# A change to a kernel

A Trainium2 kernel in raw Bass. Each change is traced through the code before it is run; then its result is given, and at the end why.

## The inputs

From the reference program:

~~~python
D_MODEL = 2048
BATCH = 1
SEQ = 256
DEPTH = 1
MEM_LEN = 256
EPS = 1e-6
POOL_WINDOWS = (2, 4, 8, 16)
POOL_GROUP_DIM = D_MODEL // 8
POOL_DIM = POOL_GROUP_DIM * len(POOL_WINDOWS)
HGRN_DK = 128
HGRN_DV = 128
HGRN_HEADS = D_MODEL // 256
HGRN_DIM = HGRN_HEADS * HGRN_DK
MIX_DIM = POOL_DIM + HGRN_DIM
IN_DIM = POOL_DIM + 4 * HGRN_DIM
CHUNK = 64
XATTN_HEADS = 4
XATTN_HEAD_DIM = D_MODEL // XATTN_HEADS
N_GROUPS = 4
EXPERTS_PER_GROUP = 4
N_EXPERTS = N_GROUPS * EXPERTS_PER_GROUP
TOP_K_INNER = 2
D_EXPERT = D_MODEL // 4
DEPTH_2 = 2
MIX_A = D_MODEL
MIX_B = D_MODEL
MIX = MIX_A + MIX_B
H_A = 8
DV_A = MIX_A // H_A
DK_A = DV_A // 2
QK_A = H_A * DK_A
H_B = 8
DB = MIX_B // H_B
CONV_W = 4
LRU_C = 8.0
SEG_SIZES = [2 * QK_A, MIX_A, MIX_A, MIX_A, H_A, H_A, MIX_B, MIX_B]
SPLIT_AT = [int(s) for s in np.cumsum(SEG_SIZES)[:-1]]
N_IN = int(sum(SEG_SIZES))
_drawn_inputs = setup_inputs
def setup_inputs(seed=0):
    out = dict(first_inputs(seed))
    for name, value in second_inputs(seed + 1).items():
        if name != "x":
            out[name + "_2"] = value
    return out
def setup_inputs(seed=0):
    import zlib
    import numpy as np
    out = dict(_drawn_inputs(seed))
    spreads = {}
    factors = {'norm_xattn': 3.342,
     'norm_mem': 5.196,
     'norm_ffn': 2.679,
     'i_bias_2': 49.152,
     'head_norm_g_2': 4.895,
     'b_a_2': 64.0,
     'b_x_2': 38.924,
     'final_g_2': 8.478}
    for name, (base, spread) in spreads.items():
        noise = np.random.default_rng([zlib.crc32(name.encode()), seed]).standard_normal(out[name].shape)
        drawn = base * np.exp(spread * noise) if base else spread * noise
        out[name] = __import__('jax').numpy.asarray(drawn.astype(out[name].dtype))
    for name, factor in factors.items():
        out[name] = (out[name] * factor).astype(out[name].dtype)
    return out
~~~

## The kernel

This version passes the check below. Parts that the changes do not touch are left out, as marked.

~~~python
from contextlib import ExitStack
import concourse.bass as bass
from concourse import mybir
ALU = mybir.AluOpType
ACT = mybir.ActivationFunctionType
AX = mybir.AxisListType
F32 = mybir.dt.float32
F32R = mybir.dt.float32r
I32 = mybir.dt.int32
U8 = mybir.dt.uint8
P = 128
S = 256
TT = S // P
D = 2048
KT = D // P
EPS = 1e-6
COLS = 512
HEADS = 8
DK = 128
XHEADS = 4
XD = D // XHEADS
GROUPS = 4
PER_GROUP = 4
EXPERTS = GROUPS * PER_GROUP
# ... lines 25 to 29 left out
CHUNKS = 4
HALVES = 2 * CHUNKS
HSLOTS = 4
RAW_FREE = HALVES
# ... lines 34 to 39 left out
        self.eng, self.sem, self.n = eng, sem, 0
# ... lines 41 to 44 left out
    def wait(self):
        self.eng.wait_ge(self.sem, self.n)
def vec_table():
    rows, tiles, at = {}, [], 0
    def put(name, n):
        nonlocal at
        rows[name] = (len(tiles), at)
# ... lines 52 to 56 left out
    at = 0
    for l in range(LAYERS):
# ... lines 59 to 61 left out
        at = 0
# ... lines 63 to 65 left out
        at = 0
    return rows, tiles
def program(nc, t, out):
    with ExitStack() as ctx:
        def sb(name, shape, dt=F32):
            return ctx.enter_context(nc.sbuf_tensor(name, shape, dt))
        def sem(name):
            return ctx.enter_context(nc.semaphore(name))
        raw = sb("raw", [P, CHUNKS, 4, COLS])
        w_hi = sb("w_hi", [P, HSLOTS, 2, COLS], F32R)
        w_lo = sb("w_lo", [P, HSLOTS, 2, COLS], F32R)
# ... lines 77 to 82 left out
        SC = sb("scratch", [P, 13584])
# ... lines 84 to 86 left out
        pick_r = w_few[:].rearrange("p w c -> p (w c)")[:, 0:TT * S].rearrange("p (t c) -> p t c", t=TT)
# ... lines 88 to 90 left out
        def few_rows(k, parts):
            at = P * (k // 4) + 8 * (k % 4)
# ... lines 93 to 100 left out
        pairs = ctx.enter_context(nc.psum_tensor("pairs", [P, 2, TT, COLS], F32))
        misc = ctx.enter_context(nc.psum_tensor("misc", [P, 4, 512], F32))
# ... lines 103 to 107 left out
        def tiny(n):
            at = small_at[0]
# ... lines 110 to 114 left out
        rstd = tiny(4).rearrange("p (e t) -> p e t", t=TT)
# ... lines 116 to 127 left out
        comb = tiny(TT * GROUPS * (PER_GROUP + 1)).rearrange("p (t g e) -> p t g e", t=TT, g=GROUPS)
# ... lines 129 to 144 left out
        rt_l = tiny(40).rearrange("p (t c) -> p t c", t=TT)
        rt_rank = tiny(4)
        rt_m, rt_m2, rt_m3, rt_dm, rt_w, rt_w1, rt_w2, rt_pg = (tiny(2) for _ in range(8))
# ... lines 148 to 153 stand in the diff
                n *= s
            ap = SC[:, at:at + n]
            if len(shape) == 2:
                return ap.rearrange("p (a b) -> p a b", a=shape[0])
            if len(shape) == 3:
                return ap.rearrange("p (a b c) -> p a b c", a=shape[0], b=shape[1])
            return ap
# ... lines 161 to 174 left out
        X = xf[:, 2048:4096].rearrange("p (h t) -> p h t", h=HEADS)
# ... lines 176 to 191 left out
        x_rows = rounded("x_rows_high", 8208, [P, TT, KT, P])
        x_rows_lo = rounded("x_rows_low", 2048, [P, TT, KT, P])
# ... lines 194 to 198 left out
        gain_b = sc(6160, D)
# ... lines 200 to 208 left out
        rank_row = sc(12976, 16)
        start_f = sc(12996, GROUPS)
        start_i = SC[:, 13000:13000 + GROUPS].bitcast(I32)
        sorted_at = sc(13004, TT)
        win_hi = rounded("win_high", 8320, [P, KT, P])
        win_lo = rounded("win_low", 8320 + KT * P, [P, KT, P])
        crowded = SC[:, 12994:12995].bitcast(I32)
        fullest = sc(12995, 1)
        qm = sc(0, HEADS, S)
        km = sc(2048, HEADS, S)
        XP = sc(4096, 4, S + CONV_W - 1)
# ... lines 220 to 238 left out
        last = [sc(at, TT, COLS) for at in (0, 4096, 5136, 6160)]
# ... lines 240 to 246 left out
        landed = [sem(f"landed{i}") for i in range(CHUNKS)]
        hi_done = sem("hi_done")
        lo_done = sem("lo_done")
        used = sem("used")
        pair_read = [sem(f"pair_read{i}") for i in range(2)]
        act_s = sem("act_s")
        dve_s = sem("dve_s")
# ... lines 254 to 308 left out
        att_o = sem("att_o")
# ... lines 310 to 312 left out
        x_rows_ok = sem("x_rows_ok")
        rt_mm = sem("rt_mm")
        rt_x = sem("rt_x")
        rt_e = sem("rt_e")
        comb_ok = sem("comb_ok")
        slots_in = sem("slots_in")
        group_ok = sem("group_ok")
        rank_mm = sem("rank_mm")
        crowd_ok = sem("crowd_ok")
        part_hi = sem("part_hi")
        part_lo = sem("part_lo")
        x_rows_low_ok = sem("x_rows_low_ok")
        pick_ok = sem("pick_ok")
        picked = sem("picked")
        pick_hi = sem("pick_hi")
        pick_lo = sem("pick_lo")
# ... lines 329 to 338 left out
        gain_in = sem("gain_in")
# ... lines 340 to 385 left out
        decay_rows = sem("decay_rows")
        inv_ok = sem("inv_ok")
# ... lines 388 to 393 stand in the diff
            eng.wait_ge(pair_read[u % 2], u // 2 + PAIR_FREE + 1)
        def finished(eng, h):
            eng.wait_ge(used, h + HALF_FREE)
# ... lines 397 to 399 left out
        for l in (None, 0, 1):
            for name in (("norm_mix", "norm_xattn", "norm_mem", "norm_ffn", "pool_scale", "lb0", "lb1",
# ... lines 402 to 404 left out
                tile, at = rows_at[name]
# ... lines 406 to 409 left out
        def row_source(name):
# ... lines 411 to 417 left out
            src = {"qk_conv": "qk_conv_2", "lru_conv": "lru_conv_w_2", "norm": "norm_g_2",
# ... lines 419 to 423 left out
        def col(name, n=0):
            tile, at = rows_at[name]
            return vecs[:, tile, at + n:at + n + 1]
        def cols(name, n):
            tile, at = rows_at[name]
            return vecs[:, tile, at:at + n]
        at_u, at_h, U, H = 0, 0, {}, {}
# ... lines 431 to 435 left out
        for name, n in (("u", 2), ("f", 2), ("q", 2), ("i", 2), ("g", 2), ("mk", 4), ("mv", 4),
                        ("wout", 4), ("wq", 4), ("wo", 4), ("moe", 48)):
            stage(name, n)
        UNITS_G = 3 * PER_GROUP
        E0 = 2 * PER_GROUP
        def moe_u(g, i):
# ... lines 442 to 447 stand in the diff
            for name, n in (("lru", 8), ("qk", 4), ("wb", 4), ("voz", 12), ("wa", 4 + l)):
                stage(f"{name}{l}", n)
# ... lines 450 to 454 left out
        w_down = t["w_down"][0].rearrange("e (c p) n -> p e c n", p=P)
# ... lines 456 to 459 left out
        def _(sp):
            def chunk(c, count, src):
                sp.wait_ge(hi_done, count)
                sp.wait_ge(lo_done, count)
                sp.dma_start(raw[:, c:c + 1] if len(src.shape) == 4 else raw[:, c], src).then_inc(landed[c], 16)
# ... lines 465 to 478 left out
            for name, (tile, at, n) in ROW_LOADS.items():
                if name != "norm_mix":
                    sp.dma_start(row_stage[at:at + n, tile, :], row_source(name)).then_inc(in_rows, 16)
# ... lines 482 to 504 left out
            for j in range(XHEADS):
                units(H["wq"] + j * HALVES, 1, wq, j * COLS)
                for i in range(2):
                    sp.wait_ge(kv_out[i], 16 * XHEADS)
                if j == 0:
                    sp.wait_ge(pw_mm, 1)
                if j >= 2:
                    sp.wait_ge(att_o, j - 1)
                sp.dma_start(kh[:, j % 2], kT_dram[j]).then_inc(kv_in[j % 2], 16)
                sp.dma_start(vh[:, j % 2], v_dram[j]).then_inc(kv_in[j % 2], 16)
            units(H["wo"], 2, wo, 0)
            sp.wait_ge(att_o, XHEADS)
# ... lines 517 to 535 stand in the diff
                sp.dma_start(w_if, w_in2[l][:, :, IG2:IG2 + 16]).then_inc(wif_in, 16)
                for j in range(4):
                    units(H[f"lru{l}"] + 2 * j * HALVES, 1, w_in2[l], XB2 + j * COLS)
                    for c in range(CHUNKS):
# ... lines 540 to 560 left out
                for j in range(4):
# ... lines 562 to 564 left out
                    sp.dma_start(Dm[:, :, 0:S], both.to_broadcast([P, 2, S])).then_inc(decay_rows, 16)
                    sp.dma_start(Dm[:, :, S:S + P], both[:, :, P:S].to_broadcast([P, 2, P])).then_inc(decay_rows, 16)
                    for r, first in enumerate((V2, O2, ZA2)):
                        units(H[f"voz{l}"] + (3 * j + r) * HALVES, 1, w_in2[l], first + j * COLS)
                if l == LAYERS - 1:
                    sp.wait_ge(bc_mm, 4 * LAYERS)
                    sp.dma_start(gain_e, t["final_g_2"].rearrange("(a d) -> a d", a=1)
                                 .to_broadcast([P, D])).then_inc(gain_in, 16)
# ... lines 573 to 576 left out
            for T in range(TT):
                for c in (0, 2, 1, 3):
# ... lines 579 to 582 left out
                    sp.dma_start(result[:, T, c * COLS:(c + 1) * COLS], last[c][:, T, :]).then_inc(stored, 16)
            sp.wait_ge(stored, 16 * 4 * TT)
        @block.tensor
        def _(pe):
            nc.tensor.sem_inc(used, HALF_FREE)
# ... lines 588 to 603 left out
            def mm_features(r, hi, lo, k, s, q, last):
                for f in range(4):
# ... lines 606 to 609 left out
                    nc.tensor.matmul(o, w_hi[:, s, q, fs], lo[:, k, :], start=False, stop=False,
                                     skip_group_check=True)
                    m = nc.tensor.matmul(o, w_lo[:, s, q, fs], hi[:, k, :], start=False, stop=last,
                                         skip_group_check=True)
# ... lines 614 to 822 left out
            last = XHEADS - 1
# ... lines 824 to 828 left out
            def route_lo(k):
                for T in range(TT):
                    m = nc.tensor.matmul(pairs[:, 0, 0, T * 40:T * 40 + 20], b_lo[:, k, T * P:(T + 1) * P],
                                         w_rout[:, 0, k, :], start=False, stop=k == KT - 1,
                                         skip_group_check=True)
# ... lines 834 to 872 left out
            def ranks():
                pe.wait_ge(group_ok, 1)
# ... lines 875 to 902 stand in the diff
                    return mm_tokens(r, hi, lo, k, s, q, last, tiles=tiles)
                def mm_window(r, hi, lo, k, s, q, last):
                    for T in range(tiles):
                        o = pairs[:, r, T, :]
                        h, l = (z[:, k, T * P:(T + 1) * P] for z in ((hi, lo) if T else (win_hi, win_lo)))
                        nc.tensor.matmul(o, h, w_hi[:, s, q, :], start=k == 0, stop=False)
# ... lines 909 to 911 left out
                def turn_pick(g):
                    pe.wait_ge(comb_ok, 1)
                    pe.wait_ge(pick_ok, g + 1)
                    pe.wait_ge(pick_lo, 4 + g)
                    if g:
                        pe.wait_ge(hid_lo, PER_GROUP * g)
                    for s in range(tiles):
                        for T in range(TT):
                            nc.tensor.matmul(misc[:, 0, s * (PER_GROUP + 1):(s + 1) * (PER_GROUP + 1)],
                                             pick[:, T, s * P:(s + 1) * P], comb[:, T, g, :],
                                             start=T == 0, stop=T == TT - 1)
                    for s in range(tiles):
                        for T in range(TT):
                            m = nc.tensor.transpose(misc[:, 1, s * S + T * P:s * S + (T + 1) * P],
                                                    pick[:, T, s * P:(s + 1) * P], ident[:])
                    m.then_inc(place_mm, 1)
                def turn_hidden(g, i):
                    pe.wait_ge(hid_ok, PER_GROUP * g + i + 1)
# ... lines 930 to 932 left out
                    else:
                        pe.wait_ge(hid_lo, PER_GROUP * g + i)
# ... lines 935 to 940 left out
                def spread_y(g, n):
# ... lines 942 to 945 left out
                    for T in range(TT):
                        for s in range(tiles):
                            at = place[:, s, T * P:(T + 1) * P]
# ... lines 949 to 952 left out
                for g in range(GROUPS):
                    for i in range(PER_GROUP):
                        for r in range(2):
                            n = 2 * i + r
                            hooks, need = {}, {}
                            if n == 0:
                                need = {0: (pick_lo, 4 + g)}
                                if g == 0:
                                    need = {2 * c: (pick_lo, c + 1) for c in range(4)}
                                if g:
                                    hooks[3] = lambda: spread_y(g - 1, 3)
                                    hooks[6] = lambda: turn_pick(g)
                                else:
# ... lines 966 to 972 stand in the diff
                                 need=need, hooks=hooks)
                    for n in range(4):
# ... lines 975 to 980 left out
                        if g == GROUPS - 1 and n:
                            hooks[7] = lambda: turn_sum(4, n - 1, "moe")
                        unit(pc(moe_u(g, E0 + n)), moe_h(g, E0 + n), n % 2, mm_slots, b_hi, b_lo,
                             need=need, hooks=hooks)
                unit(pc(U["lru0"]), H["lru0"], 0, mm_features, a_hi, a_lo, need=ready(4),
                     hooks={1: lambda: spread_y(GROUPS - 1, 3), 3: lambda: turn_sum(4, 3, "moe")})
# ... lines 987 to 994 stand in the diff
                experts(TT)
            with pe.Else():
# ... lines 997 to 1116 left out
        def _(pool):
# ... lines 1118 to 1141 left out
            for j in range(2):
# ... lines 1143 to 1145 left out
                for gg in range(2):
                    wdw = POOL_WINDOWS[2 * j + gg]
                    uu = u_sb[:, 2 * gg:2 * gg + 2, :]
                    src, dst, s = uu, win_a, 1
                    while s < wdw:
# ... lines 1151 to 1154 left out
                        src, dst, s = dst, (win_b if dst is win_a else win_a), 2 * s
# ... lines 1156 to 1165 left out
            for l in range(2, LEVELS):
# ... lines 1167 to 1171 left out
                g.tensor_tensor(Xv[:, :, 0, :], av[:, :, 0, B - 1:B].to_broadcast([P, n, B]),
                                av[:, :, 0, :], ALU.subtract).then_inc(sub_p, 1)
                pool.wait_ge(lvl_exp, l)
                g.tensor_tensor(Xv[:, :, 0, :], Xv[:, :, 0, :], kv[:, :, 0, :],
                                ALU.mult).then_inc(mul_p, 1)
            pool.wait_ge(o_ss, 1)
# ... lines 1178 to 1183 stand in the diff
            for l in range(LAYERS):
                if l:
# ... lines 1186 to 1197 left out
        def _(act):
            a = nc.scalar
            step = Steps(act, act_s)
            act.dma_start(row_stage[0:16, 0, :], row_source("norm_mix")).then_inc(in_gain, 16)
# ... lines 1202 to 1215 stand in the diff
            def read(ins, u):
                ins.then_inc(pair_read[u % 2], 1)
            def done(u_name, n, h=None):
                finished(act, H[u_name] + (n + 1) * HALVES)
            def squares_of(src, j, event=None, to=sq_part):
# ... lines 1221 to 1311 left out
            def stage_kv(n):
# ... lines 1313 to 1319 left out
                src = bank4(u) if n < 4 else pairs[:, u % 2]
# ... lines 1321 to 1419 left out
            def hidden_hi(g, i):
                act.wait_ge(hid_mm, PER_GROUP * g + i + 1)
                a.activation(b_hi[:, 4 * i:4 * i + 4, :].rearrange("p k t -> p (k t)"),
                             misc[:, 0:2].rearrange("p b c -> p (b c)"), ACT.Copy).then_inc(hid_hi, 1)
            def window_hi(g):
                act.wait_ge(comb_ok, 1)
                act.wait_ge(pick_hi, 4)
                act.wait_ge(picked, 4)
                finished(act, moe_h(g - 1, E0))
                first = nc.values_load(start_i[0:1, g:g + 1], engines=[act.engine], min_val=0, max_val=P)
                a.activation(win_hi[:], a_hi[:, :, bass.ds(first, P)].bitcast(F32), ACT.Copy)\
                 .then_inc(pick_hi, 1)
            def gathered_hi(c):
                act.wait_ge(picked, c + 1)
                for k in range(4):
                    m = a.activation(a_hi[:, 4 * c + k, :],
                                     misc[:, gather_bank(c) + k // 2, (k % 2) * S:(k % 2 + 1) * S],
                                     ACT.Identity, scale=ffn_gain[:, 4 * c + k:4 * c + k + 1])
                m.then_inc(pick_hi, 1)
# ... lines 1439 to 1444 left out
            def y_copy(g, n):
# ... lines 1446 to 1448 left out
                a.activation(y_hi_r[:], pairs[:, n % 2], ACT.Copy).then_inc(y_hi_ok, 1)
            run(2)
            act.wait_ge(rt_x, 1)
# ... lines 1452 to 1457 stand in the diff
                for i in range(PER_GROUP):
                    if i == 0:
# ... lines 1460 to 1471 stand in the diff
                for n in range(4):
                    if n == 0:
# ... lines 1474 to 1483 left out
            def lru_unit(l, m_):
# ... lines 1485 to 1494 left out
                def x_low(T):
                    if T == 0:
                        act.wait_ge(var_ok, 4)
                        act.wait_ge(x_added, 4 * (GROUPS - 1) + 3)
# ... lines 1499 to 1508 left out
                def x_top():
                    act.wait_ge(x_added, 4 * GROUPS)
# ... lines 1511 to 1688 left out
            def tile_scale(T):
                act.wait_ge(rstd_ok, 8 + T)
                act.wait_ge(last_g, 4 + T)
                for c in range(2, 4):
                    a.activation(last[c][:, T, :], last[c][:, T, :], ACT.Identity,
                                 scale=rstd[:, (7 + T) % 2, T:T + 1]).then_inc(last_a, 1)
# ... lines 1695 to 1698 left out
        def _(dve):
            v = nc.vector
            step = Steps(dve, dve_s)
            v.sem_inc(hi_done, RAW_FREE)
            v.sem_inc(lo_done, RAW_FREE)
# ... lines 1704 to 1716 stand in the diff
                dve.wait_ge(n_hi, n + 1)
                for k in range(4):
                    m = v.scalar_tensor_tensor(
                        dst_lo[:, 4 * c + k, :], misc[:, turn_bank(n) + k // 2, (k % 2) * S:(k % 2 + 1) * S],
                        col(gain, 4 * c + k), dst_hi[:, 4 * c + k, :].bitcast(F32), ALU.mult, ALU.subtract)
                m.then_inc(n_lo, 1)
            def variance(event):
# ... lines 1724 to 1726 left out
                v.tensor_scalar(var, var, 1.0 / D, EPS, ALU.mult, ALU.add).then_inc(var_ok, 1)
# ... lines 1728 to 1734 left out
            def windows():
# ... lines 1736 to 1740 left out
                v.reciprocal(inv[:, :, 0:16], inv[:, :, 0:16]).then_inc(inv_ok, 1)
# ... lines 1742 to 1746 left out
            def rows_copy():
                dve.wait_ge(rows_t, 2)
                for i, n in enumerate(row_tiles):
                    first = 0 if i else 16
# ... lines 1751 to 1760 left out
            def lam_more():
                dve.wait_ge(lam_a, 1)
                v.tensor_scalar(lam_t[2], lam_t[1], 1.0, None, ALU.add).then_inc(lam_d, 1)
            def lam_end():
# ... lines 1765 to 1767 left out
                step(v.tensor_scalar(y_, y_, -1.0, None, ALU.add)); step.wait()
                dve.wait_ge(lb_sig, 1)
                step(v.tensor_scalar(t4, y_, 0.0, None, ALU.is_equal)); step.wait()
                step(v.tensor_tensor(y_, y_, t4, ALU.add)); step.wait()
                step(v.reciprocal(y_, y_)); step.wait()
# ... lines 1773 to 1790 left out
            def by_row_x(dst, name, j):
                u = U[name] + j
                finished(dve, H[name] + (j + 1) * HALVES)
                src = pairs[:, u % 2].rearrange("p t c -> p (t c)").rearrange("p (f t) -> p f t", f=4)
# ... lines 1795 to 1939 left out
            def add_unit(name, j):
# ... lines 1941 to 1943 left out
                v.tensor_tensor(xs, pairs[:, u % 2], xs, ALU.add).then_inc(pair_read[u % 2], 1)
# ... lines 1945 to 1957 left out
            def few_low():
                dve.wait_ge(few_hi, 1)
                v.tensor_tensor(w_rout[:, 1], w_rt, w_rout[:, 0].bitcast(F32), ALU.subtract)                 .then_inc(few_lo, 1)
# ... lines 1961 to 1986 left out
            def by_row_low(j):
                dve.wait_ge(x_rows_ok, j + 1)
                for T in range(TT):
                    part = slice(32 * j, 32 * j + 32)
                    m = v.tensor_tensor(x_rows_lo[:, T, :, part],
                                        x[:, T, j * COLS:(j + 1) * COLS].rearrange("p (f k) -> p k f", k=KT),
                                        x_rows[:, T, :, part].bitcast(F32), ALU.subtract)
                m.then_inc(x_rows_low_ok, 1)
            for j in range(3):
                run(3); add_unit("wo", j); run(2); split_lo(3, j, b_hi, b_lo, "norm_ffn"); run(2)
                by_row_low(j); run(1)
# ... lines 1998 to 2003 stand in the diff
            add_unit("wo", 3)
            for k in range(4):
# ... lines 2006 to 2009 left out
                m = v.scalar_tensor_tensor(
                    b_lo[:, 12 + k, :], misc[:, turn_bank(15) + k // 2, (k % 2) * S:(k % 2 + 1) * S],
                    col("norm_ffn", 12 + k), b_hi[:, 12 + k, :].bitcast(F32), ALU.mult, ALU.subtract)
# ... lines 2013 to 2019 stand in the diff
            def b4(ap):
                return ap.to_broadcast([P, TT, 4])
            b4_rank = rt_rank.unsqueeze(1).to_broadcast([P, TT, 4])
            gl, el = rt_l[:, :, 0:4], rt_l[:, :, 4:20]
            rs = rstd[:, 1, :].unsqueeze(2)
            def first_max(dst, src, m):
                s1(v.tensor_tensor(dst, src, b4(m.unsqueeze(2)), ALU.is_equal))
                s1(v.tensor_tensor(dst, dst, b4_rank, ALU.mult))
# ... lines 2028 to 2041 stand in the diff
                s1(v.tensor_tensor(rt_t, b4_rank, b4(rt_m2.unsqueeze(2)), ALU.is_lt))
                v.tensor_tensor(rt_below, rt_t[:, 0, :], rt_t[:, 1, :], ALU.add).then_inc(group_ok, 1)
                variance(3)
            def group_weights():
                dve.wait_ge(rstd_ok, 4)
                s1(v.tensor_tensor(rt_gd, gl, b4(rt_m.unsqueeze(2)), ALU.subtract))
# ... lines 2048 to 2064 stand in the diff
                v.tensor_copy(start_i, start_f)
                s1(v.tensor_tensor(slot_of, rank_row[:, 0:8].rearrange("p (t e) -> p t e", t=TT), at,
                                   ALU.subtract))
                s1(v.tensor_tensor(slot_of, slot_of, rt_og, ALU.mult))
# ... lines 2069 to 2110 stand in the diff
                    for half_at, of in ((0, slot_of), (P, slot_past)):
                        m = v.tensor_scalar(pick_r[:, T, half_at:half_at + P], slot_f[:, half_at:half_at + P],
                                            of[:, T, g:g + 1], None, ALU.is_equal)
                m.then_inc(pick_ok, 1)
            def window_lo(g):
                dve.wait_ge(pick_lo, 4)
                dve.wait_ge(pick_hi, 4 + g)
                finished(dve, moe_h(g - 1, E0))
                first = nc.values_load(start_i[0:1, g:g + 1], engines=[dve.engine], min_val=0, max_val=P)
                v.tensor_copy(win_lo[:], a_lo[:, :, bass.ds(first, P)].bitcast(F32)).then_inc(pick_lo, 1)
            def gathered_lo(c):
                dve.wait_ge(pick_hi, c + 1)
                for k in range(4):
                    m = v.scalar_tensor_tensor(
                        a_lo[:, 4 * c + k, :],
                        misc[:, gather_bank(c) + k // 2, (k % 2) * S:(k % 2 + 1) * S],
                        ffn_gain[:, 4 * c + k:4 * c + k + 1], a_hi[:, 4 * c + k, :].bitcast(F32), ALU.mult,
                        ALU.subtract)
                m.then_inc(pick_lo, 1)
            def comb_copy(g):
                dve.wait_ge(place_mm, g + 1)
                v.tensor_copy(comb_slot.rearrange("p t e -> p (t e)"), misc[:, 0, 0:TT * (PER_GROUP + 1)])\
                 .then_inc(slot_comb, 1)
# ... lines 2134 to 2147 left out
            def hidden_lo(g, i):
                dve.wait_ge(hid_hi, PER_GROUP * g + i + 1)
                v.tensor_tensor(b_lo[:, 4 * i:4 * i + 4, :].rearrange("p k t -> p (k t)"),
                                misc[:, 0:2].rearrange("p b c -> p (b c)"),
                                b_hi[:, 4 * i:4 * i + 4, :].bitcast(F32).rearrange("p k t -> p (k t)"),
                                ALU.subtract).then_inc(hid_lo, 1)
# ... lines 2154 to 2157 left out
            def add_spread(g, n):
                dve.wait_ge(spread, 4 * g + n + 1)
                xs = x[:, :, n * COLS:(n + 1) * COLS]
                v.tensor_tensor(xs, misc[:, 2:4], xs, ALU.add).then_inc(x_added, 1)
            group_choice()
            slots()
# ... lines 2164 to 2172 stand in the diff
                        if g:
# ... lines 2174 to 2185 stand in the diff
                        run(8)
                for n in range(4):
                    if n == 0:
# ... lines 2189 to 2198 left out
            def scale_rows(r, gain, loads, tiles=range(TT)):
                dve.wait_ge(gain_in, 16 * loads)
# ... lines 2201 to 2206 left out
            def gained(j):
                dve.wait_ge(gain_in, 16)
                dve.wait_ge(x_added, 4 * (GROUPS - 1) + j + 1)
# ... lines 2210 to 2212 left out
            def final_variance():
# ... lines 2214 to 2216 left out
                v.tensor_scalar(var, var, 1.0 / D, EPS, ALU.mult, ALU.add).then_inc(var_ok, 1)
            def gained_variance():
# ... lines 2219 to 2227 left out
                v.tensor_scalar(var, var, 1.0 / D, EPS, ALU.mult, ALU.add).then_inc(var_ok, 1)
# ... lines 2229 to 2276 left out
            def conv_tile(l, i, f):
                src = XP[:, f, :]
# ... lines 2279 to 2335 left out
                def s1(ins):
                    step(ins)
                    step.wait()
# ... lines 2339 to 2368 left out
                def s1(ins):
                    step(ins)
                    step.wait()
# ... lines 2372 to 2424 left out
            for l in range(LAYERS):
                for m_ in range(16):
# ... lines 2427 to 2448 left out
                    if m_ <= 7 and m_ % 2 == 1 or 9 <= m_ <= 12:
                        i = m_ // 2 if m_ <= 7 else m_ - 5
                        at = 6 if i == 0 else 4 if i <= 4 else 3
# ... lines 2452 to 2553 left out
~~~

## The check

Each version is built for the chip and then run in the instruction-level simulator with its race detector on. The run must end, and the outputs must be finite and agree with the reference within bounds. A version can fail by a data race, a semaphore race, a deadlock, NaN or inf, wrong values, a read of memory that it has not written, or a refusal by the build. The simulator fills memory that was never written with NaN and refuses most reads of bytes that still belong to an earlier tile. The race detector takes semaphore waits and drains, with what follows from them, as order. Queue order serves between TensorE's matmuls and transposes, except in the row-tile case below; on another engine it does not order a compute instruction's write after an earlier compute instruction's read, whatever the distance. It also counts as data races, when nothing orders them, two engines on one PSUM bank and 32-partition quadrant, reads included; two matmuls from different row tiles of one tiling mode into one bank and quadrant; and two Pool instructions in which different Q7 cores both read or both write the same 16 partitions, the cores being counted from each operand's start partition. A wait on an engine's compute instruction covers its earlier compute instructions. Most reads of SBUF or PSUM bytes last written under another tensor's name are refused, padding included.

## Change 1, to the kernel above

~~~diff
--- before.py
+++ after.py
@@ -148,6 +148,7 @@
         rt_gd, rt_ge, rt_og, rt_sel, rt_t, rt_o1, rt_o2 = (
             tiny(8).rearrange("p (t c) -> p t c", t=TT) for _ in range(7))
         rt_below = rt_o2[:, 0, :]
+        rt_by = SC[:, 13488:13488 + TT * EXPERTS].rearrange("p (t g e) -> p t g e", t=TT, g=GROUPS)
         def sc(at, *shape):
             n = 1
             for s in shape:
@@ -388,6 +389,7 @@
         win_done = sem("win_done")
         xp_zero = sem("xp_zero")
         vx_ones = sem("vx_ones")
+        landed.append(sem("landed_fifth"))
         def turn_bank(n):
             return 0 if n // 4 == 4 else 2 * (n % 2)
         def copied(eng, u):
@@ -442,6 +444,38 @@
             return U["moe"] + UNITS_G * g + i
         def moe_h(g, i):
             return H["moe"] + HALVES * (UNITS_G * g + i)
+        FIFTH_LOADS = 36
+        at_slot = []
+        for n in range(CHUNKS * 48):
+            if n % 5 == 4 and n < 5 * FIFTH_LOADS:
+                at_slot.append(CHUNKS)
+            else:
+                at_slot.append((n - min((n + 1) // 5, FIFTH_LOADS)) % CHUNKS)
+        FEWER_LOADS = FIFTH_LOADS // CHUNKS
+        def chunk_place(h):
+            n = h // 2 - CHUNKS * U["moe"]
+            if 0 <= n < len(at_slot):
+                return at_slot[n]
+            return h // 2 % CHUNKS
+        def chunk_loads(h):
+            u, n = h // HALVES, h // 2 - CHUNKS * U["moe"]
+            if n < 0:
+                return u + 1
+            if n >= len(at_slot):
+                return u + 1 - FEWER_LOADS
+            before = 0 if at_slot[n] == CHUNKS else U["moe"]
+            return before + at_slot[:n + 1].count(at_slot[n])
+        def chunk_before(h):
+            n, at = h // 2 - CHUNKS * U["moe"], chunk_place(h)
+            if n >= len(at_slot):
+                return h - HALVES
+            for b in range(n - 1, -1, -1):
+                if at_slot[b] == at:
+                    return h - 2 * (n - b)
+            return -1 if at == CHUNKS else HALVES * (U["moe"] - 1) + 2 * at
+        def landing(h):
+            at = chunk_place(h)
+            return sc(6160, 4, COLS) if at == CHUNKS else raw[:, at]
         def gather_bank(c):
             return 2 * (c % 2)
         for l in range(LAYERS):
@@ -517,19 +551,29 @@
             sp.dma_start(w_rt[:, :, 0:4], rowview(t["router_group"][0])).then_inc(rt_in, 16)
             sp.dma_start(w_rt[:, :, 4:20], rowview(t["router_expert"][0])).then_inc(rt_in, 16)
             sp.dma_start(ffn_gain, t["norm_ffn"][0].rearrange("(p k) -> p k", p=P)).then_inc(rt_in, 16)
-            sp.dma_start(gain_b, t["norm_final"].rearrange("(a d) -> a d", a=1)
-                         .to_broadcast([P, D])).then_inc(gain_in, 16)
             units(H["wo"] + 2 * HALVES, 2, wo, 2 * COLS)
+            def expert_chunk(h, src):
+                last = chunk_before(h)
+                if last >= 0:
+                    sp.wait_ge(hi_done, RAW_FREE + last + 2)
+                    sp.wait_ge(lo_done, RAW_FREE + last + 2)
+                else:
+                    sp.wait_ge(att_o, XHEADS)
+                sp.dma_start(landing(h), src).then_inc(landed[chunk_place(h)], 16)
             for g in range(GROUPS):
                 for i in range(PER_GROUP):
                     e = PER_GROUP * g + i
                     for r, ww in enumerate((w_gate, w_up)):
                         for c in range(CHUNKS):
-                            chunk(c, moe_h(g, 2 * i + r) + 2 * c + 2, ww[:, e, 4 * c:4 * c + 4, :])
+                            expert_chunk(moe_h(g, 2 * i + r) + 2 * c, ww[:, e, 4 * c:4 * c + 4, :])
                 for n in range(4):
                     for c in range(CHUNKS):
-                        chunk(c, moe_h(g, E0 + n) + 2 * c + 2,
-                              w_down[:, PER_GROUP * g + c, :, n * COLS:(n + 1) * COLS])
+                        expert_chunk(moe_h(g, E0 + n) + 2 * c,
+                                     w_down[:, PER_GROUP * g + c, :, n * COLS:(n + 1) * COLS])
+                    if g == GROUPS - 1 and n == 2:
+                        sp.wait_ge(lo_done, RAW_FREE + H["moe"] + 2 * (5 * FIFTH_LOADS - 1) + 2)
+                        sp.dma_start(gain_b, t["norm_final"].rearrange("(a d) -> a d", a=1)
+                                     .to_broadcast([P, D])).then_inc(gain_in, 16)
             for l in range(LAYERS):
                 if l:
                     sp.wait_ge(mh_lo, 4 * l)
@@ -875,28 +919,27 @@
                 one = ones[:, 0:P]
                 both = rt_og.rearrange("p t c -> p (t c)")
                 nc.tensor.matmul(misc[:, 1, 0:8], upto, both, start=True, stop=False, skip_group_check=True)
-                nc.tensor.matmul(misc[:, 1, 4:20].rearrange("p (t c) -> p t c", t=2)[:, :, 0:4], one,
-                                 rt_og[:, 0:1, :].to_broadcast([P, 2, 4]), start=False, stop=False,
-                                 skip_group_check=True)
-                nc.tensor.matmul(misc[:, 1, 12:16], one, rt_og[:, 1, :], start=False, stop=False,
+                nc.tensor.matmul(misc[:, 1, 4:8], one, rt_og[:, 0, :], start=False, stop=False,
                                  skip_group_check=True)
                 pe.wait_ge(group_ok, 2)
                 nc.tensor.matmul(misc[:, 1, 0:12].rearrange("p (t c) -> p t c", t=3), one,
                                  rt_below.unsqueeze(1).to_broadcast([P, 3, 4]), start=False, stop=True,
                                  skip_group_check=True).then_inc(rank_mm, 1)
+                for T in range(TT):
+                    m = nc.tensor.matmul(pairs[:, 1, 1, 0:4], one, rt_og[:, T, :], start=T == 0, stop=T == 1)
+                m.then_inc(rank_mm, 1)
+            def gather_part(c, rows, first):
+                for k in range(4):
+                    o = misc[:, gather_bank(c) + k // 2, (k % 2) * S:(k % 2 + 1) * S]
+                    for T in range(TT):
+                        m = nc.tensor.matmul(o, rows[:, T, 4 * c + k, :], pick_r[:, T, :],
+                                             start=first and k % 2 == 0 and T == 0,
+                                             stop=not first and T == TT - 1, skip_group_check=True)
+                return m
             def gather(c):
-                if c >= 2:
-                    pe.wait_ge(pick_lo, c - 1)
-                for rows, first, last in ((x_rows, True, False), (x_rows_lo, False, True)):
-                    if c == 0:
-                        pe.wait_ge(x_rows_ok if first else x_rows_low_ok, 4)
-                    for k in range(4):
-                        o = misc[:, gather_bank(c) + k // 2, (k % 2) * S:(k % 2 + 1) * S]
-                        for T in range(TT):
-                            m = nc.tensor.matmul(o, rows[:, T, 4 * c + k, :], pick_r[:, T, :],
-                                                 start=first and k % 2 == 0 and T == 0,
-                                                 stop=last and T == TT - 1, skip_group_check=True)
-                m.then_inc(picked, 1)
+                pe.wait_ge(pick_lo, c - 1)
+                gather_part(c, x_rows, True)
+                gather_part(c, x_rows_lo, False).then_inc(picked, 1)
             pc = pair_count
             def experts(tiles):
                 def mm_slots(r, hi, lo, k, s, q, last):
@@ -966,7 +1009,7 @@
                                     hooks[0] = lambda: gather(2)
                                     hooks[2] = lambda: gather(3)
                             elif g == 0 and n == 1:
-                                hooks[0] = lambda: turn_pick(0)
+                                hooks[2] = lambda: turn_pick(0)
                             elif r == 0:
                                 hooks[2] = lambda: turn_hidden(g, i - 1)
                             unit(pc(moe_u(g, n)), moe_h(g, n), r, mm_window if g else mm_slots, a_hi, a_lo,
@@ -987,8 +1030,13 @@
             route_last()
             ranks()
             pe.wait_ge(pick_ok, 1)
+            pe.wait_ge(x_rows_ok, 4)
+            pe.wait_ge(rank_mm, 2)
             for c in range(2):
-                gather(c)
+                gather_part(c, x_rows, True)
+            pe.wait_ge(x_rows_low_ok, 4)
+            for c in range(2):
+                gather_part(c, x_rows_lo, False).then_inc(picked, 1)
             pe.wait_ge(crowd_ok, 1)
             many = nc.values_load(crowded[0:1, 0:1], engines=[pe.engine], min_val=0, max_val=P)
             with pe.If(many):
@@ -1178,6 +1226,13 @@
             g.tensor_tensor(rs16, ss16, neg_half.to_broadcast([P, 16]), ALU.pow).then_inc(o_rs, 1)
             power(2)
             g.iota(slot_i, pattern=[[1, S]], base=1, channel_multiplier=0).then_inc(slots_in, 1)
+            pool.wait_ge(x_rows_ok, 4)
+            pool.wait_ge(x_rows_low_ok, 3)
+            for T in range(TT):
+                m = g.tensor_tensor(x_rows_lo[:, T, :, 96:128],
+                                    x[:, T, 3 * COLS:4 * COLS].rearrange("p (f k) -> p k f", k=KT),
+                                    x_rows[:, T, :, 96:128].bitcast(F32), ALU.subtract)
+            m.then_inc(x_rows_low_ok, 1)
             power(3)
             power(4)
             power(5)
@@ -1202,14 +1257,13 @@
             state = [0]
             def run(n):
                 for _ in range(n):
-                    h = state[0]
-                    half(h + 1, 16 * (h // HALVES + 1), h % HALVES)
+                    half(state[0])
                     state[0] += 1
-            def half(count, load, i):
-                if i % 2 == 0:
-                    act.wait_ge(landed[i // 2], load)
-                act.wait_ge(used, count)
-                a.activation(w_hi[:, i % HSLOTS], raw[:, i // 2, 2 * (i % 2):2 * (i % 2) + 2, :],
+            def half(h):
+                if h % 2 == 0:
+                    act.wait_ge(landed[chunk_place(h)], 16 * chunk_loads(h))
+                act.wait_ge(used, h + 1)
+                a.activation(w_hi[:, h % HSLOTS], landing(h)[:, 2 * (h % 2):2 * (h % 2) + 2, :],
                              ACT.Copy).then_inc(hi_done, 1)
             def bank4(u):
                 return pairs[:, u % 2].rearrange("p t c -> p (t c)").rearrange("p (f t) -> p f t", f=4)
@@ -1452,6 +1506,7 @@
             a.activation(rt_ge, rt_gd, ACT.Exp).then_inc(rt_e, 1)
             for c in range(2):
                 gathered_hi(c)
+            run(1)
             act.wait_ge(rt_x, 2)
             a.activation(rt_w, rt_dm, ACT.Exp).then_inc(rt_e, 1)
             for g in range(GROUPS):
@@ -1460,12 +1515,13 @@
                         if g:
                             run(3); y_copy(g - 1, 3); run(5)
                         else:
-                            run(1); gathered_hi(2); run(1); gathered_hi(3); run(2)
+                            gathered_hi(2); run(1); gathered_hi(3); run(2)
                     else:
                         run(6); hidden_hi(g, i - 1); run(2)
-                    run(3)
+                    before = 3 if g or i else 5
+                    run(before)
                     silu_gate(g, i)
-                    run(2)
+                    run(5 - before)
                     if i == 0:
                         place_copy(g)
                     run(3)
@@ -1704,13 +1760,13 @@
             for r in range(2):
                 v.sem_inc(pair_read[r], PAIR_FREE)
             state = [0]
-            def half(count, i):
-                dve.wait_ge(hi_done, count)
-                v.tensor_tensor(w_lo[:, i % HSLOTS], raw[:, i // 2, 2 * (i % 2):2 * (i % 2) + 2, :],
-                                w_hi[:, i % HSLOTS].bitcast(F32), ALU.subtract).then_inc(lo_done, 1)
+            def half(h):
+                dve.wait_ge(hi_done, RAW_FREE + h + 1)
+                v.tensor_tensor(w_lo[:, h % HSLOTS], landing(h)[:, 2 * (h % 2):2 * (h % 2) + 2, :],
+                                w_hi[:, h % HSLOTS].bitcast(F32), ALU.subtract).then_inc(lo_done, 1)
             def run(n):
                 for _ in range(n):
-                    half(RAW_FREE + state[0] + 1, state[0] % HALVES)
+                    half(state[0])
                     state[0] += 1
             def split_lo(N, c, dst_hi, dst_lo, gain):
                 n = 4 * N + c
@@ -1998,6 +2054,8 @@
                 if j == 1:
                     few_low()
             dve.wait_ge(slots_in, 1)
+            for i in range(4):
+                v.memset(rt_rank[:, i:i + 1], float(4 - i))
             v.tensor_copy(slot_f, slot_i)
             v.tensor_scalar(upto, causal[:], -0.5, None, ALU.is_ge)
             run(2)
@@ -2013,7 +2071,6 @@
                 if k == 1:
                     m.then_inc(part_lo, 1)
             m.then_inc(n_lo, 1)
-            by_row_low(3)
             def s1(ins):
                 step(ins)
                 step.wait()
@@ -2028,14 +2085,9 @@
                 s1(v.tensor_reduce(rt_m2, dst, AX.X, ALU.max))
                 s1(v.tensor_tensor(dst, dst, b4(rt_m2.unsqueeze(2)), ALU.is_equal))
             def group_choice():
-                for i in range(4):
-                    m = v.memset(rt_rank[:, i:i + 1], float(4 - i))
-                step(m)
-                step.wait()
                 dve.wait_ge(rt_mm, 1)
-                r2 = pairs[:, 0, 0, 0:80].rearrange("p (t w c) -> p t w c", t=TT, w=2)
-                s1(v.tensor_copy(rt_l, r2[:, :, 0, :]))
-                s1(v.tensor_tensor(rt_l, r2[:, :, 1, :], rt_l, ALU.add))
+                s1(v.tensor_reduce(rt_l, pairs[:, 0, 0, 0:80].rearrange("p (t w c) -> p t c w", t=TT, w=2),
+                                   AX.X, ALU.add))
                 s1(v.tensor_reduce(rt_m, gl, AX.X, ALU.max))
                 first_max(rt_og, gl, rt_m)
                 v.sem_inc(group_ok, 1)
@@ -2048,17 +2100,17 @@
                 v.tensor_tensor(rt_gd, rt_gd, rs.to_broadcast([P, TT, 4]), ALU.mult).then_inc(rt_x, 1)
             def slots():
                 dve.wait_ge(rank_mm, 1)
-                s1(v.tensor_copy(rank_row, misc[:, 1, 0:16]))
-                step(v.tensor_tensor(rt_sel, rank_row[:, 0:8].rearrange("p (t e) -> p t e", t=TT), rt_og,
+                step(v.tensor_tensor(rt_sel, misc[:, 1, 0:8].rearrange("p (t e) -> p t e", t=TT), rt_og,
                                      ALU.mult))
-                s1(v.tensor_reduce(fullest, rank_row[:, 12:16], AX.X, ALU.max))
-                step(v.tensor_reduce(sorted_at, rt_sel, AX.X, ALU.add))
-                v.tensor_scalar(crowded, fullest, -float(P), 0.0, ALU.add, ALU.max)\
-                 .then_inc(crowd_ok, 1)
-                step.wait()
+                s1(v.tensor_copy(rank_row[:, 0:12], misc[:, 1, 0:12]))
+                s1(v.tensor_reduce(sorted_at, rt_sel, AX.X, ALU.add))
                 for T in range(TT):
                     m = v.tensor_scalar(pick_r[:, T, :], slot_f, sorted_at[:, T:T + 1], None, ALU.is_equal)
                 m.then_inc(pick_ok, 1)
+                dve.wait_ge(rank_mm, 2)
+                s1(v.tensor_reduce(fullest, pairs[:, 1, 1, 0:4], AX.X, ALU.max))
+                v.tensor_scalar(crowded, fullest, -float(P), 0.0, ALU.add, ALU.max)\
+                 .then_inc(crowd_ok, 1)
             def group_slots():
                 at = start_f.unsqueeze(1).to_broadcast([P, TT, GROUPS])
                 s1(v.tensor_scalar(start_f, rank_row[:, 8:12], float(P), None, ALU.min))
@@ -2069,42 +2121,32 @@
                 s1(v.tensor_scalar(slot_past, slot_of, float(P), None, ALU.is_gt))
                 step(v.tensor_tensor(slot_past, slot_past,
                                      rank_row[:, 0:8].rearrange("p (t e) -> p t e", t=TT), ALU.mult))
+            og_wide = rt_og.unsqueeze(3).to_broadcast([P, TT, GROUPS, PER_GROUP])
             def expert_choice():
-                s1(v.tensor_tensor(rt_l, rt_l, rs.to_broadcast([P, TT, 20]), ALU.mult))
-                for g in range(4):
-                    o = rt_og[:, :, g:g + 1].to_broadcast([P, TT, 4])
-                    if g == 0:
-                        s1(v.tensor_tensor(rt_sel, el[:, :, 0:4], o, ALU.mult))
-                    else:
-                        s1(v.tensor_tensor(rt_t, el[:, :, 4 * g:4 * g + 4], o, ALU.mult))
-                        s1(v.tensor_tensor(rt_sel, rt_sel, rt_t, ALU.add))
+                s1(v.tensor_tensor(rt_by, el.rearrange("p t (g e) -> p t g e", g=GROUPS), og_wide, ALU.mult))
+                s1(v.tensor_reduce(rt_sel, rt_by.rearrange("p t g e -> p t e g"), AX.X, ALU.add))
                 s1(v.tensor_reduce(rt_m, rt_sel, AX.X, ALU.max))
                 first_max(rt_o1, rt_sel, rt_m)
-                s1(v.tensor_scalar(rt_t, rt_o1, -1.0, 1.0, ALU.mult, ALU.add))
-                s1(v.tensor_tensor(rt_sel, rt_sel, rt_t, ALU.mult))
-                s1(v.tensor_scalar(rt_t, rt_o1, -3e38, None, ALU.mult))
-                s1(v.tensor_tensor(rt_sel, rt_sel, rt_t, ALU.add))
+            def other_logit():
+                s1(v.scalar_tensor_tensor(rt_sel, rt_o1, -3e38, rt_sel, ALU.mult, ALU.add))
                 s1(v.tensor_reduce(rt_m3, rt_sel, AX.X, ALU.max))
-                v.tensor_tensor(rt_dm, rt_m3, rt_m, ALU.subtract).then_inc(rt_x, 1)
+                s1(v.tensor_tensor(rt_dm, rt_m3, rt_m, ALU.subtract))
+                v.tensor_tensor(rt_dm, rt_dm, rstd[:, 1, :], ALU.mult).then_inc(rt_x, 1)
             def second_choice():
                 first_max(rt_o2, rt_sel, rt_m3)
                 dve.wait_ge(rt_e, 2)
                 s1(v.tensor_reduce(rt_pg, rt_ge, AX.X, ALU.add))
+                s1(v.scalar_tensor_tensor(rt_pg, rt_w, 1.0, rt_pg, ALU.add, ALU.mult))
                 s1(v.reciprocal(rt_pg, rt_pg))
-                s1(v.tensor_tensor(rt_pg, rt_pg, rstd[:, 1, :], ALU.mult))
+                s1(v.tensor_tensor(rt_w1, rt_pg, rstd[:, 1, :], ALU.mult))
+                s1(v.tensor_tensor(rt_w2, rt_w1, rt_w, ALU.mult))
             def combine():
-                s1(v.tensor_scalar(rt_w1, rt_w, 1.0, None, ALU.add))
-                s1(v.reciprocal(rt_w1, rt_w1))
-                s1(v.tensor_tensor(rt_w1, rt_w1, rt_pg, ALU.mult))
-                s1(v.tensor_tensor(rt_w2, rt_w1, rt_w, ALU.mult))
                 s1(v.tensor_tensor(rt_o1, rt_o1, b4(rt_w1.unsqueeze(2)), ALU.mult))
                 s1(v.tensor_tensor(rt_o2, rt_o2, b4(rt_w2.unsqueeze(2)), ALU.mult))
                 s1(v.tensor_tensor(rt_o1, rt_o1, rt_o2, ALU.add))
                 v.tensor_copy(comb[:, :, :, 4], rs.to_broadcast([P, TT, 4]))
-                for g in range(4):
-                    m = v.tensor_tensor(comb[:, :, g, 0:4], rt_o1,
-                                        rt_og[:, :, g:g + 1].to_broadcast([P, TT, 4]), ALU.mult)
-                m.then_inc(comb_ok, 1)
+                v.tensor_tensor(comb[:, :, :, 0:4], rt_o1.unsqueeze(2).to_broadcast([P, TT, GROUPS, PER_GROUP]),
+                                og_wide, ALU.mult).then_inc(comb_ok, 1)
             def choose(g):
                 dve.wait_ge(place_mm, g)
                 for T in range(TT):
@@ -2164,9 +2206,10 @@
             group_weights()
             run(1)
             expert_choice()
-            run(1)
             gathered_lo(0)
             gathered_lo(1)
+            run(1)
+            other_logit()
             for g in range(GROUPS):
                 for i in range(PER_GROUP):
                     if i == 0:
@@ -2174,12 +2217,14 @@
                             run(3); y_low(g - 1, 3); run(4)
                             add_spread(g - 1, 3); run(1)
                         else:
-                            run(1); gathered_lo(2); second_choice(); run(1); gathered_lo(3); run(2)
-                            combine(); group_slots()
+                            second_choice(); gathered_lo(2); run(2); combine(); gathered_lo(3); run(2)
                     else:
                         run(3); hidden(g, i - 1); run(4); hidden_lo(g, i - 1); run(1)
                     if i == 0:
-                        run(2 if g else 1); comb_copy(g); run(6 if g else 7)
+                        run(2 if g else 4); comb_copy(g)
+                        if g == 0:
+                            group_slots()
+                        run(6 if g else 4)
                     elif i == 2 and g < GROUPS - 1:
                         run(4); choose(g + 1); run(4)
                     else:
~~~

### Trace

1. Hunks in diff order.
 - `rt_by`: new view of SC, floats 13488..13520.
 - `landed` gains a fifth semaphore.
 - `at_slot`, `chunk_place`, `chunk_loads`, `chunk_before`, `landing`: a fifth landing buffer at `sc(6160, 4, COLS)`.
 - SP: `expert_chunk` replaces `chunk` for the experts; the `gain_b` load moves to group 3, n == 2.
 - PE `ranks`: totals move from misc bank 1, 12:16, to `pairs[:, 1, 1, 0:4]`; `rank_mm` reaches 2.
 - PE gather: high parts of c = 0, 1 first, then low parts; `turn_pick(0)` goes from hook 0 to hook 2.
 - Pool takes the fourth low part of `x_rows_lo`.
 - ACT and DVE `half(h)` use the new tables; `run` calls are reordered.
 - DVE: routing arithmetic is shortened, the `rt_rank` memsets move earlier, `group_slots` moves after `comb_copy`.

2. Slot table. n = 0..3 give slots 0..3, n = 4 gives the fifth. n = 5 gives (5-1)%4 = 0, n = 8 gives 3, n = 9 the fifth, n = 10 gives (10-2)%4 = 0. The last fifth is n = 179; n = 180 gives 144%4 = 0 and n = 191 gives 155%4 = 3. There are 36 fifth loads and 156 others, 39 per slot. Per slot, 48 loads became 39, so `FEWER_LOADS` = 9 is right, and the next stage's `u + 1 - FEWER_LOADS` matches the count of `landed`.

3. Reuse of slots. For n = 0, `chunk_before` gives HALVES*(U-1), so SP waits 8 + h - 8 + 2 = h + 2, the old value. For n = 5 it is n = 0's half, and the wait covers both its halves in `hi_done` and `lo_done`. For n = 9 it is n = 4. After n = 180 the cycle is four again, so a later `chunk` waiting on the half eight earlier still guards the same slot (192 follows 188). Each `landed` semaphore has one load in flight, because the next load waits for the consumer of the last. That satisfies the Trainium skill's DMA page, which wants one semaphore per in-flight slot.

4. Does anything else live in 6160..8208 while the fifth buffer is used? The old `gain_b` load filled exactly that range after `sp.wait_ge(att_o, XHEADS)` and had to survive until after the experts. The first fifth load waits for the same count. `x_rows_lo` ends at 6144 and `x_rows` starts at 8208. The range is free, and the name stays "scratch".

5. Is the moved `gain_b` load safe and free of a cycle? It waits `lo_done` through chunk 179, whose `lo` instruction waited for `hi_done`, so both readers are finished. Chunks through 187 are already issued, and 179 is in group 3's n == 0 down unit. `gained` and `scale_rows`, which wait for `gain_in`, are defined after the expert loop has emitted its instructions, so no expert half stands behind them. No cycle.

6. Ranks. `upto` opens misc bank 1, 0:8; the T = 0 counts add at 4:8; `rt_below` adds at 0:8 and overwrites 8:12, where the bits are clear. Columns 0:12 hold what they held. The totals open bank (1,1) of `pairs` with `start` at T = 0. Could DVE still be reading that bank? wo unit 3 is u = 29, pair 1, read by `add_unit("wo", 3)`; PE has already waited for `group_ok` 2, raised later by DVE. The read into `fullest` is followed by `crowd_ok`, which PE waits for before the expert units. Both directions are ordered, and PE's gathers meanwhile use misc banks.

7. `slots`: the two PSUM reads of bank 1 precede `pick_ok` through `s1`, and PE waits for `pick_ok` before gathering into bank 1. Each DVE instruction has one PSUM input. `rank_row` 12:16 is no longer written and no printed line reads it.

8. Gather order. c = 0 uses banks 0, 1 and c = 1 banks 2, 3, so a `start` in one leaves the other's bits alone. Low parts follow without `start` and accumulate. `gather(2)` waits `pick_lo` 1 and `gather(3)` waits 2, the readers of their banks.

9. Pool's part. It waits `x_rows_ok` 4 and `x_rows_low_ok` 3, then raises 4; PE waits for 4. DVE's three increments are ordered before Pool's. Pool reads only SBUF, over all partitions in both instructions, so cores keep their own 16. Writing columns 96:128 needs whatever guarded `by_row_low(0..2)`, covered by the count of 3. Later `x` updates wait for `spread`, which follows PE's gather, so the read of `x` is closed. `power(3)` comes after, and its inputs do not hold up `x_rows_ok`.

10. Deadlock by halves, expert halves from 0; twelve per engine in the first expert step, ACT's moved `run(1)` counted in, means four are ahead. ACT's moved `run(1)` is half 4, which needs PE to consume half 0. That half needs `crowd_ok` and `pick_lo` 1; DVE issues `gathered_lo(0)` before its half 3 and `other_logit`, and ACT issues `gathered_hi(0)` before half 4. So half 0 runs, ACT reaches `rt_x` 2, and `second_choice` gets `rt_e` 2. DVE halves 4, 5 then need ACT's 4, 5; `gathered_hi(3)` needs `gather(3)`, which needs `pick_lo` 2. PE half 6 needs `pick_lo` 4, issued after DVE half 5 and `combine`. All advance.

11. `turn_pick(0)` at hook 2 follows halves 8, 9 and 10. DVE has issued halves through 11 before `comb_copy(0)`; ACT has issued through 12 before `silu_gate`, and half 12 needs only PE's half 8. PE's halves 8, 9 and 10 wait on neither `comb_copy` nor `place_copy`. It closes.

12. Arithmetic. Logits stay unscaled, and `rt_dm` is multiplied by `rstd`, a positive factor, so the choices agree. `rt_sel + rt_o1 * -3e38` excludes the winner. `(rt_w + 1) * rt_pg` inverted, times `rstd`, equals the old `rt_w1`. The reduce over w sums the same two terms. New operands have at most three free dims, within the three 3-D patterns that the Trainium skill's DVE page gives `tensor_tensor`.

13. The four `rt_rank` memsets lost their wait. The Trainium skill says the DVE drain does not make a read after write safe. The first reader is in `first_max`, after `s1` on the `rt_l` reduce, and that wait covers earlier DVE instructions. `group_slots` now follows `comb_copy`; `choose(1)` comes many halves later, with the hi/lo/used loop in between, and `window_hi` waits through `finished`. Ordered.

14. Does `rt_by` at 13488 overlap something live? The sizes declared in lines 200 to 208 are left out; the printed neighbours end at 13006. It is inside 13584 floats and is written before it is read. No printed line contradicts it.

15. Nothing found fails. The riskiest new access is the fifth buffer over `gain_b`'s bytes, closed by `sp.wait_ge(att_o, XHEADS)` and the `lo_done` wait for chunk 179. What remains open is the unseen neighbourhood of `rt_by`. The forecast is a pass.

Verdict before the run: it passes the check (chance of passing: 77 in 100).

### Result

The version passed the check. It also gave the right result on a Trainium2 chip.

## Why change 1 passed

A near version failed with a data race:

~~~text
PsumBankConflict: PSUM bank conflict (core 0): DVE READ(misc) and the earlier PE WRITE(misc) both use PSUM bank 5, partitions 0-31, and nothing orders them: the earlier instruction is PE instruction #4668 and engine DVE is only synchronized with PE instructions through #4667.
Prior Instruction I-6974 :  PE Matmult out=[dt.float32@misc_set+524:[[2048, 128], [1, 4]]] in=[dt.float32@small_set+575:[[704, 128], [1, 4]], dt.float32@ones_set:[[256, 128], [1, 128]]] start_tensor_calc=False stop_tensor_calc=True tile_size=(128, 128) tile_position=(0, 0)  update:S[rank_mm]++1
[cut]
~~~

From that version to this one:

~~~diff
--- before.py
+++ after.py
@@ -920,13 +920,13 @@
                 both = rt_og.rearrange("p t c -> p (t c)")
                 nc.tensor.matmul(misc[:, 1, 0:8], upto, both, start=True, stop=False, skip_group_check=True)
-                nc.tensor.matmul(misc[:, 1, 4:20].rearrange("p (t c) -> p t c", t=2)[:, :, 0:4], one,
-                                 rt_og[:, 0:1, :].to_broadcast([P, 2, 4]), start=False, stop=False,
+                nc.tensor.matmul(misc[:, 1, 4:8], one, rt_og[:, 0, :], start=False, stop=False,
                                  skip_group_check=True)
                 pe.wait_ge(group_ok, 2)
                 nc.tensor.matmul(misc[:, 1, 0:12].rearrange("p (t c) -> p t c", t=3), one,
-                                 rt_below.unsqueeze(1).to_broadcast([P, 3, 4]), start=False, stop=False,
+                                 rt_below.unsqueeze(1).to_broadcast([P, 3, 4]), start=False, stop=True,
                                  skip_group_check=True).then_inc(rank_mm, 1)
-                nc.tensor.matmul(misc[:, 1, 12:16], one, rt_og[:, 1, :], start=False, stop=True,
-                                 skip_group_check=True).then_inc(rank_mm, 1)
+                for T in range(TT):
+                    m = nc.tensor.matmul(pairs[:, 1, 1, 0:4], one, rt_og[:, T, :], start=T == 0, stop=T == 1)
+                m.then_inc(rank_mm, 1)
             def gather_part(c, rows, first):
                 for k in range(4):
@@ -2103,5 +2103,5 @@
                 step(v.tensor_tensor(rt_sel, misc[:, 1, 0:8].rearrange("p (t e) -> p t e", t=TT), rt_og,
                                      ALU.mult))
-                step.wait()
+                s1(v.tensor_copy(rank_row[:, 0:12], misc[:, 1, 0:12]))
                 s1(v.tensor_reduce(sorted_at, rt_sel, AX.X, ALU.add))
                 for T in range(TT):
@@ -2109,6 +2109,5 @@
                 m.then_inc(pick_ok, 1)
                 dve.wait_ge(rank_mm, 2)
-                s1(v.tensor_copy(rank_row, misc[:, 1, 0:16]))
-                s1(v.tensor_reduce(fullest, rank_row[:, 12:16], AX.X, ALU.max))
+                s1(v.tensor_reduce(fullest, pairs[:, 1, 1, 0:4], AX.X, ALU.max))
                 v.tensor_scalar(crowded, fullest, -float(P), 0.0, ALU.add, ALU.max)\
                  .then_inc(crowd_ok, 1)
~~~

The weakest place is the early start of `slots()`: DVE reads `misc[:, 1, 0:8]` after only `dve.wait_ge(rank_mm, 1)`.

In the near version PE still had a matmul for that bank after the one that raises `rank_mm` to 1. Its message prints it: output at `misc_set+524`, which is 512 + 12, so `misc[:, 1, 12:16]`, raising `rank_mm` once more. DVE was synchronized through #4667 and this was #4668. The reader is not printed; it is likely the `rt_sel` product. Columns 0:8 and 12:16 differ, but the check's rule counts two engines on one bank and quadrant, and the Trainium skill's PSUM page says that disjoint columns still collide.

Here the last matmul that `ranks` puts on misc bank 1 is the `rt_below` one that raises `rank_mm` to 1. The totals go to `pairs[:, 1, 1, 0:4]`, another bank, and DVE reads them only after `dve.wait_ge(rank_mm, 2)`. The copy `rank_row[:, 0:12]` now precedes `pick_ok`, which PE awaits before gathering into misc bank 1. In the near version that copy followed `pick_ok`, a second likely hazard that the message does not report.

The trace in hindsight. The forecast was right. Steps 6 and 7 decided it: totals in a bank of `pairs`, both misc bank 1 reads ahead of `pick_ok`. Neither states the exact point the near version broke on, that no bank-1 matmul of `ranks` follows the one raising `rank_mm` to 1; step 15 ranked the fifth buffer as riskiest instead. The recounts hold: 36 fifth loads, 156 others, 39 per slot, unit 29 on pair 1, DVE through half 11 before `comb_copy(0)`.

Step 14 rested on left-out lines about `rt_by`'s neighbours, and step 11 on the unseen `unit` hooks. The simulator run settles both for the check; the separate chip run gave the right result.

To carry over. When a semaphore count lets a second engine read a PSUM bank earlier, check that no matmul issued after that increment still writes the same bank, whichever columns it uses, and that the reads finish before the signal that lets the bank be overwritten.
